# A change to a kernel

A Trainium2 kernel in raw Bass. Each change is traced through the code before it is run; then its result is given, and at the end why.

## The inputs

From the reference program:

~~~python
D_MODEL = 2048
BATCH = 1
SEQ = 256
DEPTH = 1
HEAD_DIM = 64
D_MIX = D_MODEL
N_MIX_HEADS = D_MIX // HEAD_DIM
N_CONV_GROUPS = N_MIX_HEADS // 4
N_FOX_HEADS = (N_MIX_HEADS - N_CONV_GROUPS) // 2
N_NSA_HEADS = N_MIX_HEADS - N_CONV_GROUPS - N_FOX_HEADS
NSA_GROUP = 4
N_NSA_KV = N_NSA_HEADS // NSA_GROUP
D_FOX = N_FOX_HEADS * HEAD_DIM
D_NSA = N_NSA_HEADS * HEAD_DIM
D_NSA_KV = N_NSA_KV * HEAD_DIM
D_CONV = N_CONV_GROUPS * HEAD_DIM
IN_SPLITS = (D_FOX, D_FOX, D_FOX, N_FOX_HEADS,
             D_NSA, D_NSA_KV, D_NSA_KV, D_NSA_KV, D_NSA_KV, D_NSA_KV, D_NSA_KV, 3 * N_NSA_HEADS,
             D_CONV, D_CONV)
D_IN = sum(IN_SPLITS)
D_FF = 4 * D_MODEL
Q_BLOCK = 128
CMP_LEN = 32
CMP_STRIDE = 16
SEL_LEN = 64
N_SEL = 16
WINDOW = 512
CONV_WIDTH = 31
N_BUCKETS = 32
MAX_DISTANCE = 128
EPS = 1e-6
NEG = -1e30
BIG = 1e9
kernel_name = "hybrid_fox_nsa_conformer_adaln_trunk"
_drawn_inputs = setup_inputs
def setup_inputs(seed: int = 0) -> dict:
    key = jax.random.key(seed)
    ks = jax.random.split(key, 24)
    n = jax.random.normal
    f32 = jnp.float32
    L, Dh = CMP_LEN, HEAD_DIM
    return {
        "x": n(ks[0], (BATCH, SEQ, D_MODEL), f32),
        "c": n(ks[1], (BATCH, D_MODEL), f32),
        "w_mod": n(ks[2], (DEPTH, D_MODEL, 6 * D_MODEL), f32) * (0.5 * D_MODEL ** -0.5),
        "b_mod": n(ks[3], (DEPTH, 6 * D_MODEL), f32) * 0.02,
        "norm1_g": 1.0 + 0.05 * n(ks[4], (DEPTH, D_MODEL), f32),
        "w_in": n(ks[5], (DEPTH, D_MODEL, D_IN), f32) * D_MODEL ** -0.5,
        "b_f": jax.random.uniform(ks[6], (DEPTH, N_FOX_HEADS), f32, 3.0, 6.0),
        "w_cmp_k": n(ks[7], (DEPTH, L, Dh, Dh), f32) * (L * Dh) ** -0.5,
        "w_cmp_v": n(ks[8], (DEPTH, L, Dh, Dh), f32) * (L * Dh) ** -0.5,
        "pos_cmp": n(ks[9], (DEPTH, L, Dh), f32) * 0.5,
        "conv_w": n(ks[10], (DEPTH, CONV_WIDTH, D_CONV), f32) * CONV_WIDTH ** -0.5,
        "conv_b": n(ks[11], (DEPTH, D_CONV), f32) * 0.02,
        "conv_ln_g": 1.0 + 0.05 * n(ks[12], (DEPTH, D_CONV), f32),
        "conv_ln_b": n(ks[13], (DEPTH, D_CONV), f32) * 0.02,
        "w_out": n(ks[14], (DEPTH, D_MIX, D_MODEL), f32) * D_MIX ** -0.5,
        "norm2_g": 1.0 + 0.05 * n(ks[15], (DEPTH, D_MODEL), f32),
        "w_mlp1": n(ks[16], (DEPTH, D_MODEL, D_FF), f32) * D_MODEL ** -0.5,
        "w_mlp2": n(ks[17], (DEPTH, D_FF, D_MODEL), f32) * D_FF ** -0.5,
        "rel_bias": n(ks[18], (N_BUCKETS, N_NSA_HEADS), f32) * 0.5,
        "final_g": 1.0 + 0.05 * n(ks[19], (D_MODEL,), f32),
    }
def setup_inputs(seed=0):
    import zlib
    import numpy as np
    out = dict(_drawn_inputs(seed))
    spreads = {}
    factors = {'norm1_g': 6.885,
     'b_f': 4.004,
     'conv_b': 29.718,
     'conv_ln_g': 24.863,
     'conv_ln_b': 62.929,
     'rel_bias': 2.702,
     'norm2_g': 4.973,
     'pos_cmp': 3.029}
    for name, (base, spread) in spreads.items():
        noise = np.random.default_rng([zlib.crc32(name.encode()), seed]).standard_normal(out[name].shape)
        drawn = base * np.exp(spread * noise) if base else spread * noise
        out[name] = __import__('jax').numpy.asarray(drawn.astype(out[name].dtype))
    for name, factor in factors.items():
        out[name] = (out[name] * factor).astype(out[name].dtype)
    return out
~~~

## The kernel

This version passes the check below. Parts that the changes do not touch are left out, as marked.

~~~python
import math
from contextlib import ExitStack
import numpy as np
import concourse.bass as bass
from concourse import mybir
P = 128
D = 2048
S = 256
TT = S // P
KT = D // P
FF = 4 * D
HD = 64
NFOX = 12
NNSA = 12
# ... lines 15 to 22 left out
GW = 512
# ... lines 24 to 28 left out
QUARTERS = 4
HALVES = 8
# ... lines 31 to 60 left out
G_OUT = N_IN
G_MLP = G_OUT + 4
# ... lines 63 to 71 left out
FOX_STEPS = NFOX + 1
# ... lines 73 to 79 left out
OUT_PAIR = (1, 0, 2, 3)
EARLY_PAIR = (None, None, 1, 0)
OUT_END = [last_half(i, range(8)) for i in range(4)]
EARLY_END = [last_half(i, range(3)) for i in range(4)]
LAST_OUT = IN_HALVES + OUT_HALVES - 1
BY_TILE = 4
RAW_B = (1, 2, 3)
PRE_ITEMS = 4
# ... lines 88 to 98 left out
NSA_TURN = NSA_SLOT + AHEAD
# ... lines 100 to 118 left out
def pairs(step):
    first, count, t = (0, NFOX, step) if step < FOX_STEPS else (NFOX, 2 * NNSA, step - FOX_STEPS)
# ... lines 121 to 145 left out
FIRST_UP += [(i, j) for j in range(4, 8) for i in range(4)]
UP_PAIR = (0, 1, 2, 3)
END_ORDER = (4, 5, 6, 7, 0, 1, 2, 3)
# ... lines 149 to 154 stand in the diff
def view(ap, dims, shift=0):
    return bass.AP(ap.tensor, ap.offset + shift, [list(ap.ap[0])] + [list(d) for d in dims])
def build(nc, x_d, c_d, wmod_d, bcol_d, bmod_d, n1_d, n2_d, fg_d, main_d, tail_d, bf_d, wck_d, wcv_d, pos_d,
          convw_d, convb_d, lng_d, lnb_d, rel_d, onehot_d, out_d):
# ... lines 159 to 164 stand in the diff
            return where.enter_context(nc.sbuf_tensor(name, shape, dt))
        def sem(name):
            return ctx.enter_context(nc.semaphore(name))
        raw = [sb(f"raw{i}", [P, 4 * GW]) for i in range(4)]
        w_hi = [sb(f"w_hi{i}", [P, 2 * GW], f32r) for i in range(4)]
# ... lines 170 to 175 stand in the diff
        tri = sb("tri", [P, P])
        causal = sb("causal", [P, S])
        neg_id = sb("neg_id", [P, NFOX])
# ... lines 179 to 216 left out
        def at(name, start, shape, dt=f32):
            return nc.alloc_sbuf_tensor_at(name, shape, dt, offset=arena_at + start)
        def in_hold(name, start, shape, dt=f32):
            return nc.alloc_sbuf_tensor_at(name, shape, dt, offset=hold_at + start)
        K = 1024
# ... lines 222 to 254 left out
        f_split = at("f_split", AT_XN + 20 * K, [P, 3 * P], f32r)
        fox_hi = at("fox_hi", 0, [P, 6, S], f32r)
        fox_lo = at("fox_lo", 6 * K, [P, 6, S], f32r)
# ... lines 258 to 263 stand in the diff
        xn2 = at("xn2", 48 * K, [P, TT, D])
        late = at("late", 48 * K, [P, 2, D])
        late_raw = [at(f"late_raw{i}", start, [P, D]) for i, start in enumerate((0, 8 * K, 32 * K, 40 * K))]
        h2_f = [at(f"h2_f{i}", 64 * K + 2 * K * i, [P, 2 * S]) for i in range(2)]
        upd = at("upd", 64 * K, [P, TT * GW])
        relu = at("relu", 64 * K, [P, 4 * S])
        u_hi = at("u_hi", 0, [P, KT, S], f32r)
# ... lines 271 to 276 stand in the diff
        rstd_b = in_hold("rstd_b", 30 * K, [P, S])
        p_cmp_t = z_t[:, 21:24, :]
        var_b, root_b, inv_b, newton_b = (conv_in[:, i, 0:S] for i in range(4))
        quad = [ctx.enter_context(nc.psum_tensor(f"quad{i}", [P, 4 * GW], f32)) for i in range(2)]
        pair = [quad[i // 2][:, i % 2 * 2 * GW:(i % 2 + 1) * 2 * GW] for i in range(4)]
# ... lines 282 to 293 left out
        raw_full = [sem(f"raw_full{i}") for i in range(4)]
        mod_full = [sem(f"mod_full{i}") for i in range(2)]
        late_full = [sem(f"late_full{i}") for i in range(4)]
        hi_done = sem("hi_done")
        lo_done = sem("lo_done")
        pe_half = sem("pe_half")
        evac_act = sem("evac_act")
        evac_dve = sem("evac_dve")
# ... lines 302 to 314 left out
        raw_ps = sem("raw_ps")
# ... lines 316 to 322 left out
        xn_ok = sem("xn_ok")
        xn_act = sem("xn_act")
        late_ok = sem("late_ok")
        last_sum = sem("last_sum")
# ... lines 327 to 336 left out
        u_ready = sem("u_ready")
        dve_c = sem("dve_c")
# ... lines 339 to 383 left out
        up_used = sem("up_used")
        up_square = sem("up_square")
# ... lines 386 to 390 left out
        x2_sum = sem("x2_sum")
        fg_in = sem("fg_in")
        y_gain = sem("y_gain")
# ... lines 394 to 400 stand in the diff
            by_feature = bank[:, :].rearrange("p (k t) -> p k t", k=4)
            if g == CA:
                return [(conv_in[:, :, CONV_W - 1:], by_feature)]
            if g == CG:
                return [(conv_y[:, :, :], by_feature)]
            by_token = bank[:, :].rearrange("p (t n) -> p t n", t=TT)
# ... lines 407 to 435 left out
        def _(sp):
            def weights(g, q):
                sp.wait_ge(lo_done, (g - 1) * 8 + 2 * q + 2)
                sp.dma_start(raw[q][:, :], main_d[g * 4 + q, :, :]).then_inc(raw_full[q], 16)
            def modulation(m, slot):
                sp.wait_ge(mod_step, m)
                sp.dma_start(mod_raw[slot][:, :], wmod_d[m, :, :]).then_inc(mod_full[slot], 16)
            def late_modulation(j):
                if j >= LATE_SLOTS:
                    sp.wait_ge(mod_step, MOD_LATE + j - LATE_SLOTS + 2)
                dst, full, _ = late_buffer(j)
# ... lines 447 to 455 left out
            def early_modulation(m, steps):
                sp.wait_ge(mod_step, steps)
                dst, full, _ = mod_buffer(m)
# ... lines 459 to 473 left out
            def small_loads():
# ... lines 475 to 479 left out
                for dst, src in loads:
                    sp.dma_start(dst, src).then_inc(small_in, 16)
            def next_quarter(r):
                sp.wait_ge(lo_done, 2 * (r - 4) + 2)
                g, q = IN_QUARTERS[r] if r < N_IN_Q else (None, None)
                if g == TL:
                    sp.dma_start(raw[r % 4][:, 0:4 * TAIL], tail_d[q, :, :]).then_inc(raw_full[r % 4], 16)
                else:
                    sp.dma_start(raw[r % 4][:, :], main_d[r, :, :]).then_inc(raw_full[r % 4], 16)
# ... lines 489 to 491 left out
            for turn, (half, _) in enumerate(TURNS):
# ... lines 493 to 502 left out
                if turn == X2_TURN:
                    sp.wait_ge(mt_ps, 6)
                    for tt in range(TT):
                        sp.dma_start(x2[:, tt, 0:2 * GW], x_d[tt * P:(tt + 1) * P, 0:2 * GW]).then_inc(x2_in, 16)
                    late_modulation(3)
                if turn == NSA_TURN + 12:
                    sp.wait_ge(pe_half, max(EARLY_END[2:] + [last_half(i, range(3)) for i in range(2)]))
                    late_modulation(2)
            sp.wait_ge(x2_sum, 3)
            sp.wait_ge(pe_half, IN_HALVES + OUT_HALVES - 3)
            late_modulation(4)
            late_modulation(5)
            m = MOD_LATE + LATE_SLOTS
            def mlp_loads(q):
# ... lines 517 to 523 stand in the diff
                    weights(G_MLP + n // 8 + 1, n // 2 % 4)
                for _ in range(LATE_LOADS.get(n, 0)):
                    late_modulation(m - MOD_LATE)
                    m += 1
# ... lines 528 to 537 stand in the diff
                        sp.wait_ge(done, 2 * tt + n + 1)
                        cols = slice(*parts[n])
                        sp.dma_start(out_d[tt * P:(tt + 1) * P, cols], y_out[tt][:, cols]).then_inc(y_out_s, 16)
            sp.wait_ge(y_out_s, 8 * 16)
        @block.gpsimd
        def _(pool):
# ... lines 544 to 567 left out
            nc.gpsimd.memset(bias_p[:, :], NEG).then_inc(consts, 1)
            def compressed_zeros():
                pool.wait_ge(pe_half, IN_HALVES)
                pool.wait_ge(mt_ps, 3)
# ... lines 572 to 577 stand in the diff
                    for i in (2, 3):
                        pool.wait_ge(early_scaled, i - 1)
                        pool.dma_start(early[i - 2][:, :].rearrange("p (t n) -> p t n", t=TT),
                                       x_d[:, i * GW:(i + 1) * GW].rearrange("(t p) n -> p t n", p=P),
                                       accum_op=ALU.add).then_inc(early_x, 16)
                a = acc[1 - s]
                pool.wait_ge(mod_step, (1, MOD_G2 + 1)[s])
# ... lines 585 to 590 stand in the diff
            act.wait_ge(c_in, 16)
            A(c_tmp[:, :], c_col[:, :], ACT.Sigmoid).then_inc(c_sig, 1)
            def sqrt_table(n):
# ... lines 594 to 604 left out
            for n in range(2):
                act.wait_ge(c_ps, n + 1)
                cols = slice(n * (D // 2), (n + 1) * (D // 2))
                A(acc[0][:, cols], quad[0][:, cols], ACT.Copy).then_inc(c_row, 1)
# ... lines 609 to 611 left out
            def scale_x(half):
                act.wait_ge(rstd_ok, 1)
                cols = slice(half * (D // 2), (half + 1) * (D // 2))
                for tt in range(TT):
                    A(x_a[:, tt, cols], x_a[:, tt, cols], ACT.Copy, scale=rstd[:, tt:tt + 1]).then_inc(xn_ok, 1)
            def copy_x(b):
                act.wait_ge(xt_ps, b + 1)
                A(xn_t[:, 2 * b:2 * b + 2, :], aux[b % 2][:, :].rearrange("p (k t) -> p k t", k=2),
                  ACT.Copy).then_inc(xt_ok, 1)
            def weight_hi(g, j, width=GW, end=False):
                act.wait_ge(raw_full[j // 2], (g + 1) * 16)
                dst = end_hi[j - 4] if end else w_hi[j % 4]
# ... lines 624 to 629 stand in the diff
                act.wait_ge(col_ok, b + 1)
                act.wait_ge(xt_ok, b + 1)
                if b >= 2:
# ... lines 633 to 637 left out
                A(act_hi[:, 2 * b:2 * b + 2, :], h_f[b % 2][:, :].rearrange("p (k t) -> p k t", k=2), ACT.Copy)\
                    .then_inc(h_hi, 1)
            def bias_rows():
                act.wait_ge(consts, 1)
                act.wait_ge(bias_ps, 1)
                A(bias_p[:, P - 1:P - 1 + S], aux[3][0:NNSA, 0:S], ACT.Copy, scale=SCALE).then_inc(bias_row, 1)
                act.wait_ge(bias_row, 1)
                act.dma_start(bias_scratch[:, :], bias_p[:, :]).then_inc(bias_out, 16)
            def copy_result(u):
                act.wait_ge(pe_half, UNIT_END[u])
# ... lines 648 to 717 left out
            for turn, (half, step) in enumerate(TURNS):
# ... lines 719 to 735 left out
                if step is not None:
                    scored, transposed, _ = pairs(step)
# ... lines 738 to 768 left out
                if turn in (NSA_TURN - PRE_ITEMS + 1, NSA_TURN - PRE_ITEMS + 2):
                    part = turn - NSA_TURN + PRE_ITEMS - 1
# ... lines 771 to 822 left out
            def normalized(b):
# ... lines 824 to 826 left out
                else:
                    act.wait_ge(xt_ps, KT // 2 + b - KT // 4 + 1)
                    A(late_tile(b), aux[b % 2][:, :], ACT.Copy).then_inc(late_ok, 1)
            def first_relu(i):
                if i:
                    act.wait_ge(u_ready, i)
                A(relu[:, :], pair[UP_PAIR[i]][:, :], ACT.Relu).then_inc(up_used, 1)
            def copy_rest(q, i):
                act.wait_ge(u_ready, q * 4 + i)
                banks = quad[i % 2][:, :].rearrange("p (m h t) -> p m h t", m=4, h=2)
                A(relu[:, :].rearrange("p (k t) -> p k t", k=4), banks[:, :, 1, :], ACT.Copy).then_inc(up_copy, 1)
            def cast_up(q, i):
                act.wait_ge(up_square, q * 4 + (i - 3))
# ... lines 840 to 842 left out
            for n in range(4, 8 * HALVES):
# ... lines 844 to 849 left out
                for i in range(4):
                    if n == relu_half(i):
                        act.wait_ge(pe_half, G_MLP * 8 + 28 + i + 1)
                        first_relu(i)
                weight_hi(G_MLP + n // 8, n % 8)
            def mlp_quarter(q, final=False):
                for i in range(8):
                    g = q * 8 + (G_MLP + i)
                    for j in range(HALVES):
                        if j == 4 and 1 <= i <= 4:
                            act.wait_ge(pe_half, g * 8)
# ... lines 861 to 866 stand in the diff
                        if final and (i, j) == (5, 2):
                            act.wait_ge(pe_mod, 5)
                            for cg in range(4):
                                A(acc[0][:, cg * GW:(cg + 1) * GW], aux[cg][:, :], ACT.Copy)\
# ... lines 871 to 876 stand in the diff
                            squares(2, 2, SUMS - 1, mod_raw)
            with act.Fori(1, QUARTERS - 1) as q:
                mlp_quarter(q)
            mlp_quarter(QUARTERS - 1, final=True)
# ... lines 881 to 895 left out
        def _(pe):
            mm = nc.tensor.matmul
            def feature_rows(par, j, k, kk, begin, end):
                for m in range(4):
                    out = pair[par][:, m * S:(m + 1) * S]
                    cols = slice(kk * GW + m * P, kk * GW + (m + 1) * P)
                    hi, lo = w_hi[j % 4][:, cols], w_lo[j % 4][:, cols]
# ... lines 903 to 906 left out
            def merged_rows(par, j, k, kk, begin, end):
                for m in range(4):
                    out = quad[par][:, m * GW:(m + 1) * GW]
                    cols = slice(kk * GW + m * P, kk * GW + (m + 1) * P)
                    mm(out, w_hi[j % 4][:, cols], act_both[:, k, :, :].rearrange("p h t -> p (h t)"),
                       start=begin, stop=False, skip_group_check=True)
                    last = mm(out[:, 0:S], w_lo[j % 4][:, cols], act_hi[:, k, :], start=False, stop=end,
                              skip_group_check=True)
                return last
            def token_rows(par, j, k, kk, a_hi, a_lo, begin, end, width=GW, tiles=range(TT), weights=None):
                for tt in tiles:
                    out = pair[par][:, tt * GW:tt * GW + width]
                    cols = slice(kk * width, (kk + 1) * width)
# ... lines 920 to 928 stand in the diff
                    pe.wait_ge(lo_done, g * 8 + (j + 1))
                    for kk in range(2):
                        k = 2 * j + kk
                        last = merged_rows(par, j, k, kk, k == 0, k == KT - 1)
                    last.then_inc(pe_half, 1)
            def down_group(q, cg, gates=False):
                g = q * 8 + (G_MLP + 4 + cg)
                for j in range(HALVES):
                    if gates and j == 6:
                        pe.wait_ge(up_used, 4 * QUARTERS)
                        pe.wait_ge(mod_step, 6 * KT + 1)
                        rows(0, [aux[n][:, :] for n in range(4)])
                    pe.wait_ge(u_ready, q * 4 + (j // 2 + 1))
                    pe.wait_ge(lo_done, g * 8 + (j + 1))
# ... lines 943 to 948 stand in the diff
                for tt in range(TT):
                    for n, j in enumerate(END_ORDER):
                        if tt == 0:
                            pe.wait_ge(u_ready, (QUARTERS - 1) * 4 + (j // 2 + 1))
                            pe.wait_ge(lo_done, g * 8 + (n + 1))
                        weights = (w_hi[j], w_lo[j]) if j < 4 else (end_hi[j - 4], end_lo[j - 4])
# ... lines 955 to 959 left out
            def half_in(n):
                u, j = HALF_AT[n]
                g, q0, nq, at, opened, closed = UNITS[u]
                if j == 0 and opened and BEFORE[u] is not None:
                    if BEFORE[u] in COPIED:
                        pe.wait_ge(evac_act, COPIED.index(BEFORE[u]) + 1)
                    else:
                        pe.wait_ge(evac_add, ADDED.index(BEFORE[u]) + 1)
                pe.wait_ge(h_ready, 2 * q0 + j + 1)
                pe.wait_ge(lo_done, n + 1)
                for kk in range(2):
                    k = 4 * q0 + 2 * j + kk
                    begin = opened and j == kk == 0
                    end = closed and j == 2 * nq - 1 and kk == 1
# ... lines 974 to 977 left out
                last.then_inc(pe_half, 1)
# ... lines 979 to 989 left out
            def x_transposes(b):
                pe.wait_ge(xn_ok, TT if b < KT // 4 else 2 * TT)
# ... lines 992 to 1003 left out
            def half_out(n, tiles=range(TT)):
# ... lines 1005 to 1020 left out
                hi, lo = (fox_hi, fox_lo) if j < 3 else (nsa_hi, nsa_lo) if j < 6 else (conv_hi, conv_lo)
                for kk in range(2):
                    begin = kk == 0 and (j == 0 or i >= 2 and j == 6)
                    end = kk == 1 and n + 1 in (OUT_END[i], EARLY_END[i] if i >= 2 else None)
# ... lines 1025 to 1267 left out
            def first_half():
                pe.wait_ge(first_hi, 2 * TT)
                pe.wait_ge(lo_done, G_MLP * 8 + 1)
                for k in range(2):
                    for m in range(4):
                        out = pair[UP_PAIR[0]][:, m * S:(m + 1) * S]
                        cols = slice(k * GW + m * P, k * GW + (m + 1) * P)
                        mm(out, w_hi[0][:, cols], act_hi[:, k, :], start=k == 0 and m % 2 == 0, stop=False,
                           skip_group_check=True)
                        mm(out, w_lo[0][:, cols], act_hi[:, k, :], start=False, stop=False, skip_group_check=True)
                pe.wait_ge(h2_ready, 1)
                for k in range(2):
                    for m in range(4):
                        out = pair[UP_PAIR[0]][:, m * S:(m + 1) * S]
                        cols = slice(k * GW + m * P, k * GW + (m + 1) * P)
                        last = mm(out, w_hi[0][:, cols], act_lo[:, k, :], start=False, stop=False,
                                  skip_group_check=True)
                last.then_inc(pe_half, 1)
            def first_up():
# ... lines 1287 to 1290 left out
                pe.wait_ge(evac_dve, 4)
                first_half()
                for n, (i, j) in enumerate(FIRST_UP):
# ... lines 1294 to 1304 left out
                    pe.wait_ge(lo_done, G_MLP * 8 + n + 1)
                    for kk in range(2):
                        k = 2 * j + kk
                        last = feature_rows(UP_PAIR[i], n, k, kk, k == 0, k == KT - 1)
                    last.then_inc(pe_half, 1)
# ... lines 1310 to 1316 stand in the diff
            for cg in range(4):
                pe.wait_ge(up_used, cg + 1)
                down_group(0, cg)
# ... lines 1320 to 1327 stand in the diff
                if cg == 2:
                    pe.wait_ge(gate_row, 8)
                down_group(QUARTERS - 1, cg, cg == 0)
            last_down_group()
        @block.vector
        def _(dve):
# ... lines 1334 to 1336 left out
            def link(ins):
                ins.then_inc(dve_c, 1)
                chain[0] += 1
                dve.wait_ge(dve_c, chain[0])
            def weight_lo(g, j, width=GW, last=None):
                dve.wait_ge(hi_done, g * 8 + ((j if last is None else last) + 1))
                end = last is not None and j >= 4
                hi, lo = (end_hi[j - 4], end_lo[j - 4]) if end else (w_hi[j % 4], w_lo[j % 4])
                TTn(lo[:, 0:2 * width], block_half(raw, j, width), hi[:, 0:2 * width].bitcast(f32), ALU.subtract)\
                    .then_inc(lo_done, 1)
# ... lines 1347 to 1352 left out
            def modulation_row(m, k, gate, src, full, arrivals, first=False):
# ... lines 1354 to 1358 left out
                STT(out, src[:, :], c_act[:, bass.ds(k, 1)], out, ALU.mult, ALU.add).then_inc(mod_step, 1)
# ... lines 1360 to 1365 left out
            def scale_shift(first, count, done, gain, at):
# ... lines 1367 to 1369 left out
                STT(scale_h[:, at:at + count], view(m_sum[:, cols], [[2, count]], 1), 1.0, gain[:, at:at + count],
                    ALU.add, ALU.mult).then_inc(col_ok, 1)
# ... lines 1372 to 1458 left out
            def outputs(unit):
# ... lines 1460 to 1463 left out
                bank = view(o_bank, [[4 * HD, TT], [HD, 4], [1, HD]])
# ... lines 1465 to 1498 left out
            def mix_lo(n):
                dve.wait_ge(mt_hi, n + 1)
                hi, lo, k = (fox_hi, fox_lo, 2 * n) if n < 3 else (nsa_hi, nsa_lo, 2 * n - 6)
# ... lines 1502 to 1517 left out
            def last_residual(tt):
                cols = slice(3 * GW, 4 * GW)
                bank = bank3[OUT_PAIR[3]]
# ... lines 1521 to 1577 left out
            for turn, (half, step) in enumerate(TURNS):
# ... lines 1579 to 1585 left out
                if step is not None:
                    scored, _, summed = pairs(step)
# ... lines 1588 to 1621 left out
                if turn == F_SLOT + AHEAD:
# ... lines 1623 to 1627 left out
                    for base in (0, HD):
                        sums, rest = spare[base:base + NFOX, 0:3 * P], base + HD // 2
# ... lines 1630 to 1733 left out
            TS(xn2[:, 0, NORM_LATE], x2[:, 0, NORM_LATE], rstd[:, 0:1], None, ALU.mult).then_inc(xn_ok, 1)
            def first_square(i):
                tiles = slice(4 * i, 4 * i + 4)
                r3 = relu[:, :].rearrange("p (k t) -> p k t", k=4)
                dve.wait_ge(up_used, i + 1)
                TTn(relu[:, :], relu[:, :], relu[:, :], ALU.mult).then_inc(u_step, 1)
                dve.wait_ge(u_step, 2 * i + 1)
                v.tensor_copy(u_hi[:, tiles, :], r3).then_inc(u_step, 1)
                dve.wait_ge(u_step, 2 * i + 2)
                TTn(u_lo[:, tiles, :], r3, u_hi[:, tiles, :].bitcast(f32), ALU.subtract).then_inc(u_ready, 1)
            def up_sum(q, i):
# ... lines 1745 to 1747 left out
                TTn(r3, r3, banks[:, :, 0, :], ALU.add).then_inc(up_used, 1)
                dve.wait_ge(up_used, q * 4 + (i + 1))
                STT(relu[:, :], relu[:, :], 0.0, relu[:, :], ALU.max, ALU.mult).then_inc(up_square, 1)
            def up_rest(q, i):
                tiles = slice(4 * i, 4 * i + 4)
                dve.wait_ge(u_cast, q * 4 + (i - 3))
                TTn(u_lo[:, tiles, :], relu[:, :].rearrange("p (k t) -> p k t", k=4),
                    u_hi[:, tiles, :].bitcast(f32), ALU.subtract).then_inc(u_ready, 1)
            def down_sum(q, cg, first=False):
                cols = slice(cg * GW, (cg + 1) * GW)
                dve.wait_ge(pe_half, q * 64 + 8 * (G_MLP + 4 + cg + 1))
                if first:
                    v.tensor_copy(y[:, :, cols], bank3[cg]).then_inc(evac_dve, 1)
# ... lines 1761 to 1767 stand in the diff
                    cols = slice(cg * GW, (cg + 1) * GW)
                    link(TTn(y[:, :, cols], y[:, :, cols], view(acc[0][:, cols], [[0, TT], [1, GW]]), ALU.mult))
                    TTn(x2[:, :, cols], x2[:, :, cols], y[:, :, cols], ALU.add).then_inc(x2_sum, 1)
                    yield
# ... lines 1772 to 1777 stand in the diff
                TTn(x2[:, :, cols], x2[:, :, cols], upd3, ALU.add).then_inc(x2_sum, 1)
                dve.wait_ge(x2_sum, 8 + cg + 1)
                TTn(y[:, :, cols], x2[:, :, cols], view(acc[1][:, cols], [[0, TT], [1, GW]]), ALU.mult)\
# ... lines 1781 to 1802 stand in the diff
                            gate2_row(q, i)
            def gate2_row(q, i, first=False):
                modulation_row(q * 4 + (5 * KT + i), q * 4 + i, 1, mod_raw[i % 2], mod_full[i % 2],
                               q * 32 + 16 * (MOD_USES[MOD_LATE - 2] + 3 + i // 2 + 1), first)
# ... lines 1807 to 1809 left out
            for n in range(4, 8 * HALVES):
# ... lines 1811 to 1817 left out
                if n % 8 == 4 and n // 8 >= 5:
                    down_sum(0, n // 8 - 5, first=True)
                weight_lo(G_MLP + n // 8, n % 8)
                if n in LATE_MODS:
                    j = LATE_AHEAD + LATE_MODS.index(n)
                    modulation_column(MOD_LATE + j, *late_buffer(j))
                if n in LATE_SCALE:
                    at, count, done = LATE_SCALE[n]
# ... lines 1826 to 1835 stand in the diff
                dve.wait_ge(x2_sum, SUMS - 1)
                for n in range(2):
                    cols, bank = end_half(n), slice(n * (GW // 2), (n + 1) * (GW // 2))
                    link(TTn(upd3[:, tt, bank], bank3[3][:, tt, bank], acc[0][:, cols], ALU.mult))
                    TTn(x2[:, tt, cols], x2[:, tt, cols], upd3[:, tt, bank], ALU.add).then_inc(end_sum, 1)
                cols = slice(3 * GW, 4 * GW)
                dve.wait_ge(end_sum, 2 * tt + 2)
                TTn(y[:, tt, cols], x2[:, tt, cols], acc[1][:, cols], ALU.mult).then_inc(y_gain, 1)
            def last_rms(tt):
# ... lines 1845 to 1848 left out
                STT(mean_sq[:, at], ssq_end[:, tt, 1:2], 1.0 / D, part_ms[:, at], ALU.mult, ALU.add).then_inc(dve_ms, 1)
# ... lines 1850 to 1867 left out
def blocks(w):
    n = w.shape[1] // GW
    return w.reshape(4, 4, P, n, GW).transpose(3, 0, 2, 1, 4).reshape(n * 4, P, 4 * GW)
def by_partition(a, tiles):
    return np.ascontiguousarray(np.asarray(a).reshape(tiles, P).T)
def kernel(x, c, w_mod, b_mod, norm1_g, w_in, b_f, w_cmp_k, w_cmp_v, pos_cmp, conv_w, conv_b, conv_ln_g,
# ... lines 1874 to 1888 left out
    at = dict(zip(names, np.split(w_in, np.cumsum(sizes)[:-1], axis=1)))
# ... lines 1890 to 1895 left out
    w1, w2 = np.asarray(w_mlp1)[0], np.asarray(w_mlp2)[0]
    w_o = blocks(np.asarray(w_out)[0]).reshape(16, P, 2, 2 * GW).transpose(0, 2, 1, 3).reshape(32, P, 2 * GW)
    w_o = w_o[[8 * i + j for i, j in OUT_ITEMS]].reshape(16, 2, P, 2 * GW).transpose(0, 2, 1, 3).reshape(16, P, 4 * GW)
    w_i = np.stack([quarters[g][q] for g, q in IN_QUARTERS])
    w_i[:4] = w_i[:4].reshape(4, P, 2, 2 * GW).transpose(2, 0, 1, 3).reshape(4, 2, P, 2 * GW).transpose(0, 2, 1, 3)\
        .reshape(4, P, 4 * GW)
    stream = [w_i, w_o]
    first_up = blocks(w1[:, :D]).reshape(16, P, 2, 2 * GW).transpose(0, 2, 1, 3).reshape(32, P, 2 * GW)
# ... lines 1904 to 1910 stand in the diff
        "c": by_partition(c, KT),
        "w_mod": np.concatenate([w_h1, mod[:, g1].reshape(KT, P, D), w_h2, mod[:, g2].reshape(KT, P, D)]),
        "b_mod_cols": np.concatenate([b_h1, b_h2], axis=1),
# ... lines 1914 to 1916 left out
        "final_g": np.asarray(final_g).reshape(1, D),
        "w_main": np.concatenate(stream),
# ... lines 1919 to 1943 left out
~~~

## The check

Each version is built for the chip and then run in the instruction-level simulator with its race detector on. The run must end, and the outputs must be finite and agree with the reference within bounds. A version can fail by a data race, a semaphore race, a deadlock, NaN or inf, wrong values, a read of memory that it has not written, or a refusal by the build. The simulator fills memory that was never written with NaN and refuses most reads of bytes that still belong to an earlier tile. The race detector takes semaphore waits and drains, with what follows from them, as order. Queue order serves between TensorE's matmuls and transposes, except in the row-tile case below; on another engine it does not order a compute instruction's write after an earlier compute instruction's read, whatever the distance. It also counts as data races, when nothing orders them, two engines on one PSUM bank and 32-partition quadrant, reads included; two matmuls from different row tiles of one tiling mode into one bank and quadrant; and two Pool instructions in which different Q7 cores both read or both write the same 16 partitions, the cores being counted from each operand's start partition. A wait on an engine's compute instruction covers its earlier compute instructions. Most reads of SBUF or PSUM bytes last written under another tensor's name are refused, padding included.

## Change 1, to the kernel above

~~~diff
--- before.py
+++ after.py
@@ -149,6 +149,12 @@
 LATE_SCALE = {6: (8, 2, MOD_LATE + 4), 12: (10, 2, MOD_LATE + 8), 18: (12, 2, MOD_LATE + 12), 24: (14, 2, MOD_G2)}
 LATE_H = {13: 4, 17: 5, 21: 6, 26: 7}
 G2_ROW_AT = (42, 47, 53, 59)
+HW = GW // 2
+SPLIT_HALVES = (1, 3, 5)
+N_SPLIT = len(SPLIT_HALVES)
+SPLIT_QUARTERS = range(1, QUARTERS - 1)
+def split_of(cg, j):
+    return cg * N_SPLIT + SPLIT_HALVES.index(j)
 def relu_half(i):
     return 32 + 2 * i
 H_AT = {12: 2, 20: 3, 27: 4, 33: 5, 39: 6, 45: 7}
@@ -159,6 +165,7 @@
     f32, f32r = mybir.dt.float32, mybir.dt.float32r
     ALU, ACT, AX = mybir.AluOpType, mybir.ActivationFunctionType, mybir.AxisListType
     bias_scratch = nc.dram_tensor("bias_scratch", (NNSA, BPAD), f32, kind="Internal").ap()
+    x2_scratch = nc.dram_tensor("x2_scratch", (P, TT * D), f32, kind="Internal").ap()
     ctx = ExitStack()
     with ctx:
         def sb(name, shape, dt=f32, where=ctx):
@@ -170,6 +177,7 @@
         w_lo = [sb(f"w_lo{i}", [P, 2 * GW], f32r) for i in range(4)]
         mod_raw = [sb(f"mod_raw{i}", [P, D]) for i in range(2)]
         acc = [sb(f"acc{i}", [P, D]) for i in range(2)]
+        acc_at, mod_at = nc.sbuf_base - 4 * D, nc.sbuf_base - 16 * D
         ident = sb("ident", [P, P])
         ones = sb("ones", [P, P])
         ones_conv = sb("ones_conv", [P, P])
@@ -258,6 +266,7 @@
         conv_hi = at("conv_hi", 38 * K, [P, CT, S], f32r)
         conv_lo = in_hold("conv_lo", 28 * K, [P, CT, S], f32r)
         early = [at("early2", 32 * K, [P, TT * GW]), sb("early3", [P, TT * GW])]
+        early_at = nc.sbuf_base - 4 * TT * GW
         p_cmp = at("p_cmp", AT_XN, [P, TT, NNSA, 32])
         s_cmp = at("s_cmp", AT_XN + 3 * K, [P, TT, NNSA, 16])
         x2 = at("x2", 16 * K, [P, TT, D])
@@ -271,6 +280,15 @@
         u_lo = at("u_lo", 32 * K, [P, KT, S], f32r)
         y = at("y", 48 * K, [P, TT, D])
         y_out = [raw[i] for i in range(2)]
+        def split_parts(name, starts, width):
+            sums = [nc.alloc_sbuf_tensor_at(f"{name}_sum{i}", [P, width], f32, offset=start + 4 * width)
+                    for i, start in enumerate(starts)]
+            hi, lo = ([nc.alloc_sbuf_tensor_at(f"{name}_{part}{i}", [P, width], f32r, offset=start + 4 * width * n)
+                       for i, start in enumerate(starts)] for n, part in enumerate(("hi", "lo")))
+            return sums, hi, lo
+        shared = at("shared", 16 * K, [P, 4, 2 * GW])
+        t_sum, t_hi, t_lo = split_parts("t", [mod_at + 4 * D * i for i in range(2)], 2 * GW)
+        s_sum, s_hi, s_lo = split_parts("s", [early_at, acc_at, acc_at + 8 * GW], GW)
         end_hi = [in_hold(f"end_hi{i}", 4 * K * i, [P, 2 * GW], f32r) for i in range(4)]
         end_lo = [in_hold(f"end_lo{i}", 16 * K + 4 * K * i, [P, 2 * GW], f32r) for i in range(4)]
         x_r = {b: in_hold(f"x_r{b}", (22 + 2 * b) * K, [P, 2 * S]) for b in RAW_B}
@@ -394,7 +412,20 @@
         y_ok = sem("y_ok")
         y_ok_act = sem("y_ok_act")
         y_out_s = sem("y_out_s")
+        x2_saved = sem("x2_saved")
+        x2_back = sem("x2_back")
+        shared_zero = sem("shared_zero")
+        shared_used = sem("shared_used")
+        s_made = sem("s_made")
+        s_cast = sem("s_cast")
+        s_split = sem("s_split")
+        t_step = sem("t_step")
+        t_made = sem("t_made")
+        t_cast = sem("t_cast")
+        t_done = sem("t_done")
         N_SMALL = 7
+        def half_end(q, i, j):
+            return (q * 8 + (G_MLP + i)) * 8 + (j + 1)
         def block_half(tensor, j, width):
             return tensor[(j // 2) % 4][:, (j % 2) * 2 * width:(j % 2 + 1) * 2 * width]
         def results_of(g, bank):
@@ -517,7 +548,13 @@
                 for i in range(8):
                     for r in range(4):
                         weights(q * 8 + (G_MLP + i), r)
-                        if i < 4 and r == 1:
+                        if q == QUARTERS - 1 and (i, r) == (3, 3):
+                            sp.wait_ge(shared_used, 1)
+                            sp.dma_start(x2[:, :, :].rearrange("p t n -> p (t n)"), x2_scratch[:, :])\
+                                .then_inc(x2_back, 16)
+                        if i < 4 and r == 3:
+                            if i < 2:
+                                sp.wait_ge(pe_half, half_end(q, -1, SPLIT_HALVES[-1]))
                             modulation(q * 4 + (5 * KT + i), i % 2)
             for n in range(8 * HALVES):
                 if n % 2 and n // 2 + 4 < 4 * HALVES:
@@ -528,10 +565,15 @@
                 if n in (25, 26) + G2_ROW_AT[0:2]:
                     modulation(m, m % 2)
                     m += 1
-            sp.wait_ge(evac_dve, 4)
+                if n == 20:
+                    sp.wait_ge(x2_sum, 4)
+                    sp.wait_ge(last_sum, 1)
+                    sp.dma_start(x2_scratch[:, :], x2[:, :, :].rearrange("p t n -> p (t n)")).then_inc(x2_saved, 16)
+            for q in SPLIT_QUARTERS:
+                mlp_loads(q)
+            sp.wait_ge(pe_half, half_end(QUARTERS - 1, -1, SPLIT_HALVES[-1]))
             sp.dma_start(acc[1][:, :], fg_d.to_broadcast([P, D])).then_inc(fg_in, 16)
-            with sp.Fori(1, QUARTERS) as q:
-                mlp_loads(q)
+            mlp_loads(QUARTERS - 1)
             for tt in range(TT):
                 for n in range(2):
                     for parts, done in ((DVE_PARTS, y_ok), (ACT_PARTS, y_ok_act)):
@@ -572,6 +614,12 @@
                 for dst, value in ((k_cmp[:, :, :], 0.0), (v_cmp_t[:, :, :], 0.0), (v_cmp[:, :, :], 0.0),
                                    (s_cmp[:, :, :, :], NEG), (p_cmp[:, :, :, 16:32], 0.0)):
                     nc.gpsimd.memset(dst, value).then_inc(zeros, 1)
+            def shared_zeros():
+                pool.wait_ge(x2_saved, 16)
+                pool.wait_ge(xn_ok, 2 * TT + 1)
+                pool.wait_ge(xn_act, 1)
+                pool.wait_ge(raw_ps, len(RAW_B))
+                nc.gpsimd.memset(shared[:, :, :], 0.0).then_inc(shared_zero, 1)
             for s in range(2):
                 if s:
                     compressed_zeros()
@@ -585,6 +633,8 @@
                 nc.gpsimd.memset(a[:, :], 0.0).then_inc(acc_zero, 1)
                 pool.wait_ge(acc_zero, s + 1)
                 pool.dma_start(a[0:1, :], bmod_d[s:s + 1, :]).then_inc(acc_init[s], 16)
+                if s:
+                    shared_zeros()
         @block.scalar
         def _(act):
             A = nc.scalar.activation
@@ -624,6 +674,18 @@
                 if not end and not (isinstance(g, int) and g == 0 and j < 4):
                     act.wait_ge(pe_half, g * 8 + j - 3)
                 A(dst[:, 0:2 * width], block_half(raw, j, width), ACT.Copy).then_inc(hi_done, 1)
+            def split_hi(q, i, j):
+                g = q * 8 + (G_MLP + i)
+                act.wait_ge(raw_full[j // 2], (g + 1) * 16)
+                act.wait_ge(pe_half, g * 8 + j - 3)
+                A(w_hi[j % 4][:, HW:4 * HW], block_half(raw, j, GW)[:, HW:4 * HW], ACT.Copy).then_inc(hi_done, 1)
+            def combined_hi(q, i, j):
+                n = split_of(i - 4, j)
+                act.wait_ge(t_made, q * 4 * N_SPLIT + (n + 1 - 4 * N_SPLIT))
+                A(t_hi[n % 2][:, :], t_sum[n % 2][:, :], ACT.Copy).then_inc(t_cast, 1)
+            def sums_hi(q, i):
+                act.wait_ge(s_made, q * N_SPLIT + (i + 1 - N_SPLIT))
+                A(s_hi[i][:, :], s_sum[i][:, :], ACT.Copy).then_inc(s_cast, 1)
             def weight_hi_in(n):
                 weight_hi(n // 8, n % 8, TAIL if n < IN_HALVES and UNITS[HALF_AT[n][0]][0] == TL else GW)
             def scale_shift(b):
@@ -861,6 +923,8 @@
                             copy_rest(q, i - 1)
                         if j == 6 and 1 <= i <= 4:
                             cast_up(q, i - 1)
+                        if j == 7 and 1 <= i <= N_SPLIT and not final:
+                            sums_hi(q, i - 1)
                         if final and (i, j) in ((6, 3), (6, 7)):
                             n = ((6, 3), (6, 7)).index((i, j))
                             squares(2, n, SUMS - 3 + n, mod_raw)
@@ -871,6 +935,9 @@
                                     .then_inc(gate_row, 1)
                         if final and i == 7:
                             weight_hi(g, END_ORDER[j], end=END_ORDER[j] >= 4)
+                        elif i >= 4 and j in SPLIT_HALVES and not final:
+                            split_hi(q, i, j)
+                            combined_hi(q, i, j)
                         else:
                             weight_hi(g, j)
                         if final and (i, j) == (7, 7):
@@ -920,9 +987,9 @@
                     hi, lo = weights if weights else (w_hi[j % 4], w_lo[j % 4])
                     hi, lo = hi[:, cols], lo[:, cols]
                     t_hi, t_lo = a_hi[:, k, tt * P:(tt + 1) * P], a_lo[:, k, tt * P:(tt + 1) * P]
-                    mm(out, t_hi, hi, start=begin, stop=False)
-                    mm(out, t_hi, lo, start=False, stop=False)
-                    last = mm(out, t_lo, hi, start=False, stop=end)
+                    mm(out, t_hi, hi, start=begin, stop=False, skip_group_check=True)
+                    mm(out, t_hi, lo, start=False, stop=False, skip_group_check=True)
+                    last = mm(out, t_lo, hi, start=False, stop=end, skip_group_check=True)
                 return last
             def up_group(g, par):
                 for j in range(HALVES):
@@ -943,6 +1010,44 @@
                     for kk in range(2):
                         k = 2 * j + kk
                         last = token_rows(cg, j, k, kk, u_hi, u_lo, k == 0, k == KT - 1)
+                    last.then_inc(pe_half, 1)
+            def split_half(q, cg, j):
+                n = split_of(cg, j)
+                first, last = j == SPLIT_HALVES[0], j == SPLIT_HALVES[-1]
+                bank = quad[cg % 2]
+                plain, mixed = ([bank[:, (4 * h + m) * HW:(4 * h + m + 1) * HW] for m in range(4)] for h in range(2))
+                b11, b21, b22 = ((w_hi[j % 4][:, m * HW:(m + 1) * HW], w_lo[j % 4][:, m * HW:(m + 1) * HW])
+                                 for m in range(1, 4))
+                t1, t3, t2, t4 = ((t_hi[n % 2][:, m * HW:(m + 1) * HW], t_lo[n % 2][:, m * HW:(m + 1) * HW])
+                                  for m in range(4))
+                a11, a12, a22 = ((u_hi[:, 2 * j + k, tt * P:(tt + 1) * P], u_lo[:, 2 * j + k, tt * P:(tt + 1) * P])
+                                 for tt, k in ((0, 0), (0, 1), (1, 1)))
+                s1, s3, s2, s4 = ((s_hi[j // 2][:, m * P:(m + 1) * P], s_lo[j // 2][:, m * P:(m + 1) * P])
+                                  for m in range(4))
+                def product(out, a, b, begin=False):
+                    mm(out, a[0], b[0], start=begin, stop=False, skip_group_check=True)
+                    mm(out, a[0], b[1], start=False, stop=False, skip_group_check=True)
+                    return mm(out, a[1], b[0], start=False, stop=last, skip_group_check=True)
+                pe.wait_ge(s_split, q * N_SPLIT + (j // 2 + 1 - N_SPLIT))
+                product(mixed[0], a11, b11, first)
+                product(plain[0], a12, b21)
+                product(plain[1], s4, b22)
+                pe.wait_ge(t_done, q * 4 * N_SPLIT + (n + 1 - 4 * N_SPLIT))
+                product(mixed[1], s2, t2)
+                product(mixed[2], s1, t1, first)
+                product(mixed[3], s3, t3)
+                return product(plain[2], a22, t4)
+            def split_group(q, cg):
+                g = q * 8 + (G_MLP + 4 + cg)
+                for j in range(HALVES):
+                    pe.wait_ge(u_ready, q * 4 + (j // 2 + 1))
+                    pe.wait_ge(lo_done, g * 8 + (j + 1))
+                    if j in SPLIT_HALVES:
+                        last = split_half(q, cg, j)
+                    else:
+                        for kk in range(2):
+                            k = 2 * j + kk
+                            last = token_rows(2 * (cg % 2), j, k, kk, u_hi, u_lo, k == 0, k == KT - 1)
                     last.then_inc(pe_half, 1)
             def last_down_group():
                 g = N_GROUPS - 1
@@ -1310,7 +1415,7 @@
             def mlp_up(q):
                 with pe.Fori(0, 2) as i:
                     for par in range(2):
-                        pe.wait_ge(evac_dve, q * 4 + (2 + 2 * par))
+                        pe.wait_ge(evac_dve, q * 4 + (3 + par))
                         pe.wait_ge(up_used, q * 4 + i * 2 + (par - 1))
                         up_group(q * 8 + i * 2 + (G_MLP + par), par)
             first_up()
@@ -1320,8 +1425,11 @@
             with pe.Fori(1, QUARTERS - 1) as q:
                 mlp_up(q)
                 for cg in range(4):
-                    pe.wait_ge(up_used, q * 4 + (3 + cg // 2))
-                    down_group(q, cg)
+                    if cg < 2:
+                        pe.wait_ge(up_used, q * 4 + (3 + cg))
+                    else:
+                        pe.wait_ge(evac_dve, q * 4 + (4 + cg - 1))
+                    split_group(q, cg)
             mlp_up(QUARTERS - 1)
             for cg in range(3):
                 pe.wait_ge(up_used, (QUARTERS - 1) * 4 + (3 + cg // 2))
@@ -1761,7 +1869,70 @@
                 else:
                     dve.wait_ge(evac_dve, q * 4 + (cg + 1))
                     TTn(y[:, :, cols], y[:, :, cols], bank3[cg], ALU.add).then_inc(evac_dve, 1)
+            def split_sum(q, cg):
+                cols = slice(cg * GW, (cg + 1) * GW)
+                bank = quad[cg % 2]
+                dve.wait_ge(pe_half, half_end(q, 4 + cg, HALVES - 1))
+                dve.wait_ge(shared_zero, 1)
+                TTn(shared[:, cg, :], shared[:, cg, :], bank[:, 2 * GW:4 * GW], ALU.add)
+                TTn(y[:, :, cols], y[:, :, cols], bank[:, 0:2 * GW].rearrange("p (t n) -> p t n", t=TT), ALU.add)\
+                    .then_inc(evac_dve, 1)
+            def token_sums(q, i):
+                dve.wait_ge(up_square, q * 4 + (i - 3))
+                r4 = relu[:, :].rearrange("p (k t) -> p k t", k=4)
+                a11, a21, a12, a22 = (r4[:, 2 + k, tt * P:(tt + 1) * P] for k, tt in ((0, 0), (0, 1), (1, 0), (1, 1)))
+                s1, s3, s2, s4 = (s_sum[i][:, m * P:(m + 1) * P] for m in range(4))
+                link(TTn(s1, a21, a22, ALU.add))
+                TTn(s3, a11, a21, ALU.subtract)
+                link(TTn(s2, s1, a11, ALU.subtract))
+                TTn(s4, a12, s2, ALU.subtract).then_inc(s_made, 1)
+            def sums_lo(q, i):
+                dve.wait_ge(s_cast, q * N_SPLIT + (i + 1 - N_SPLIT))
+                TTn(s_lo[i][:, :], s_sum[i][:, :], s_hi[i][:, :].bitcast(f32), ALU.subtract).then_inc(s_split, 1)
+            def weight_sums(q, i, j):
+                n = split_of(i - 4, j)
+                g = q * 8 + (G_MLP + i)
+                dve.wait_ge(raw_full[j // 2], (g + 1) * 16)
+                if j < SPLIT_HALVES[2]:
+                    if i > 4:
+                        dve.wait_ge(pe_half, half_end(q, i - 1, j + 2))
+                else:
+                    dve.wait_ge(pe_half, half_end(q, i, SPLIT_HALVES[0]))
+                half = block_half(raw, j, GW)
+                t1, t3, t2, t4 = (t_sum[n % 2][:, m * HW:(m + 1) * HW] for m in range(4))
+                link(TTn(view(t_sum[n % 2][:, :], [[HW, 2], [1, HW]]), view(half, [[3 * HW, 2], [1, HW]]),
+                         view(half, [[-HW, 2], [1, HW]], HW), ALU.subtract))
+                link(TTn(t2, half[:, 3 * HW:4 * HW], t1, ALU.subtract))
+                TTn(t4, half[:, 2 * HW:3 * HW], t2, ALU.subtract).then_inc(t_made, 1)
+            def split_lo(q, i, j):
+                n = split_of(i - 4, j)
+                g = q * 8 + (G_MLP + i)
+                dve.wait_ge(hi_done, g * 8 + (j + 1))
+                TTn(w_lo[j % 4][:, HW:4 * HW], block_half(raw, j, GW)[:, HW:4 * HW],
+                    w_hi[j % 4][:, HW:4 * HW].bitcast(f32), ALU.subtract).then_inc(lo_done, 1)
+                dve.wait_ge(t_cast, q * 4 * N_SPLIT + (n + 1 - 4 * N_SPLIT))
+                TTn(t_lo[n % 2][:, :], t_sum[n % 2][:, :], t_hi[n % 2][:, :].bitcast(f32), ALU.subtract).then_inc(t_done, 1)
+            def shared_sums():
+                parts = shared[:, :, :].rearrange("p g (m n) -> p g m n", m=4)
+                m1, m6, m5, m7 = (parts[:, :, m, :] for m in range(4))
+                y4 = y[:, :, :].rearrange("p t (g n) -> p t g n", g=4)
+                link(TTn(m6, m6, m1, ALU.add))
+                yield
+                link(TTn(m7, m7, m6, ALU.add))
+                yield
+                link(TTn(y4[:, 0, :, :], y4[:, 0, :, :], shared[:, :, 0:GW], ALU.add))
+                yield
+                y5 = y4.rearrange("p t g (h n) -> p t g h n", h=2)
+                link(TTn(y5[:, 1, :, :, :], y5[:, 1, :, :, :], view(shared[:, :, :], [[2 * GW, 4], [0, 2], [1, HW]], 3 * HW),
+                         ALU.add))
+                yield
+                last = y5[:, :, :, 1, :]
+                TTn(last, last, view(shared[:, :, :], [[0, TT], [2 * GW, 4], [1, HW]], 2 * HW), ALU.add)\
+                    .then_inc(shared_used, 1)
+                dve.wait_ge(shared_used, 1)
+                yield
             def gate_y():
+                dve.wait_ge(x2_back, 16)
                 dve.wait_ge(gate_row, 8)
                 dve.wait_ge(evac_dve, 4 + 4 * (QUARTERS - 1))
                 for cg in range(4):
@@ -1772,6 +1943,7 @@
             def down_last(cg):
                 cols = slice(cg * GW, (cg + 1) * GW)
                 done = 4 * QUARTERS + cg + 1
+                dve.wait_ge(fg_in, 16)
                 dve.wait_ge(pe_half, 8 * (N_GROUPS - 4 + cg + 1))
                 gated(bank3[cg], acc[0], cols, 8 + cg)
                 dve.wait_ge(evac_dve, done)
@@ -1781,22 +1953,39 @@
                     .then_inc(y_gain, 1)
             def mlp_quarter(q, final=False):
                 gating = gate_y()
+                sharing = shared_sums()
                 for i in range(8):
                     for j in range(HALVES):
+                        split = not final and i >= 4 and j in SPLIT_HALVES
+                        if not final and i >= 4 and j + 1 in SPLIT_HALVES[0:2]:
+                            weight_sums(q, i, j + 1)
+                        if split and j == SPLIT_HALVES[2]:
+                            weight_sums(q, i, j)
+                        if final and (i, j) in ((0, 6), (1, 2), (1, 4), (2, 2), (2, 4)):
+                            next(sharing)
                         if final and (i, j) in ((6, 0), (6, 4), (7, 6)):
                             down_last(((6, 0), (6, 4), (7, 6)).index((i, j)))
                         if j == 4 and i >= 5 and not final:
-                            down_sum(q, i - 5)
+                            split_sum(q, i - 5)
                         if j == 4 and i == 0:
-                            down_sum(q - 1, 3, isinstance(q, int) and q == 1)
+                            if q == 1:
+                                down_sum(0, 3, True)
+                            else:
+                                split_sum(q - 1, 3)
                         if j == 5 and 1 <= i <= 4:
                             up_sum(q, i - 1)
+                        if j == 6 and 1 <= i <= N_SPLIT and not final:
+                            token_sums(q, i - 1)
                         if j == 6 and 1 <= i <= 4:
                             up_rest(q, i - 1)
+                        if j == 7 and 1 <= i <= N_SPLIT and not final:
+                            sums_lo(q, i - 1)
                         if final and (i, j) in ((5, 4), (5, 5), (5, 6), (5, 7)):
                             next(gating)
                         if final and i == 7:
                             weight_lo(N_GROUPS - 1, END_ORDER[j], last=j)
+                        elif split:
+                            split_lo(q, i, j)
                         else:
                             weight_lo(q * 8 + (G_MLP + i), j)
                         if i < 4 and j == 3:
@@ -1826,10 +2015,8 @@
                     scale_shift(KT + at, count, done, n2, at)
                 if n in G2_ROW_AT:
                     gate2_row(0, G2_ROW_AT.index(n), n == G2_ROW_AT[0])
-            mlp_quarter(1)
-            with dve.Fori(2, QUARTERS - 1) as q:
+            for q in SPLIT_QUARTERS:
                 mlp_quarter(q)
-            dve.wait_ge(fg_in, 16)
             mlp_quarter(QUARTERS - 1, final=True)
             def last_rows(tt):
                 dve.wait_ge(end_tile, tt + 1)
@@ -1904,7 +2091,13 @@
     first_up = first_up[[8 * i + j for i, j in FIRST_UP]].reshape(16, 2, P, 2 * GW).transpose(0, 2, 1, 3)
     stream += [first_up.reshape(16, P, 4 * GW), blocks(w2[:D])]
     for q in range(1, QUARTERS):
-        stream += [blocks(w1[:, q * D:(q + 1) * D]), blocks(w2[q * D:(q + 1) * D])]
+        down = blocks(w2[q * D:(q + 1) * D])
+        if q in SPLIT_QUARTERS:
+            down = down.reshape(4, 8 // 2, P, 2, 4, HW)
+            for j in SPLIT_HALVES:
+                down[:, j // 2, :, j % 2] = down[:, j // 2, :, j % 2][:, :, [1, 0, 2, 3]]
+            down = down.reshape(16, P, 4 * GW)
+        stream += [blocks(w1[:, q * D:(q + 1) * D]), down]
     w_cmp = [np.asarray(w)[0].reshape(2, CMP_STRIDE, HD, HD).transpose(0, 2, 1, 3) for w in (w_cmp_k, w_cmp_v)]
     host = {
         "x": np.asarray(x).reshape(S, D),
~~~

### Trace

1. Hunks in order.
 - Constants and `split_of`: 3 split halves per column group, quarters 1 and 2.
 - `x2_scratch` in DRAM.
 - `acc_at`, `mod_at`, `early_at`: addresses of existing tensors.
 - `t_*` over `mod_raw`, `s_*` over `early3` and `acc[1]`, `shared` over `x2`.
 - Eleven semaphores and `half_end`.
 - SP: `mod_raw` loads moved to r == 3, `x2` saved and restored, `fg_d` loaded later.
 - Pool: `shared_zeros`.
 - ACT: `split_hi`, `combined_hi`, `sums_hi`.
 - PE: `split_half`, `split_group`, new waits in `mlp_up`.
 - DVE: `split_sum`, `token_sums`, `weight_sums`, `shared_sums`, unrolled quarters.
 - Host: two HW pieces swapped in split halves.

2. Algebra. The host order `[1, 0, 2, 3]` gives the pieces b12, b11, b21, b22. `weight_sums` forms pieces 0 and 3 minus pieces 1 and 0: t1 = b12-b11, t3 = b22-b12. Then t2 = b22-t1 and t4 = b21-t2. Tokens: s1 = a21+a22, s3 = a11-a21, s2 = s1-a11, s4 = a12-s2. The direct outputs are C11 += a12 b21, C12 += s4 b22, C21 += a22 t4. `shared_sums` gives C11 += M1, C12 += M1+M6+M5, C21 += M1+M6+M7, C22 += M1+M6+M7+M5. This is Winograd's form with t4's sign turned, so the values are right. Token tiles: i = 1 reads r4 tiles 2 and 3, global 6 and 7, and j = 3 reads 2j = 6 and 7. These agree.

3. Do the PSUM flags clear a partial sum? `mixed[0]` starts bank 2 of the quad and `mixed[1]` follows with clear bits; `mixed[2]` starts bank 3 before `mixed[3]`. The plain banks start at k == 0. The Trainium skill's PSUM page says a first matmul clears the whole bank's bits and a later one overwrites where they are clear, so both mixed pairs begin correctly. Later split halves carry begin False.

4. Overlays. D = 2048, so each `mod_raw` is 8192 B. The four tensors ending at `sbuf_base` take 16*D = 32768 B, so `mod_at` is `mod_raw[0]`. `t_hi` occupies 0..4095 and `t_sum`/`t_lo` 4096..8191. Each `s` set takes 4096 B; two fill `acc[1]`. The in-place `t_lo = t_sum - t_hi` writes under the new name, which PE reads; the next `t_sum` is written before it is read.

5. Is a t buffer rewritten under PE? n = 3 (cg 1, j 1) replaces n = 1 (cg 0, j 3), and the wait is `half_end(q, i - 1, j + 2)`, half 3. At j = 3 the wait is on half 5; at j = 5 on half 1 of the same group. For i = 4, `mod_raw`'s reader is the gate row at (3,3), and the `link` in `token_sums` at (3,6) covers it. The next `mod_raw` loads wait for the previous group's half 5, later than the last uses n = 10 and 11.

6. s buffers. Quarter 2's first `token_sums` is at (1,6), after `split_sum(1, 3)` at (0,4) waited for quarter 1's last half. `fg_d` waits for `half_end(3, -1, 5)`, after PE's last s use, and `down_last` waits `fg_in`.

7. PE waits. After quarter q, group cg, `evac_dve` is 4 + 4q + cg + 1. cg = 2 waits 4q+5, which is cg 0 in the same quad; cg = 3 waits 4q+6, cg 1. In `mlp_up`, par 0 waits 4q+3, the previous quarter's cg 2, and par 1 waits 4q+4, its cg 3. The quads are free in each case.

8. Deadlock? DVE at (7,0) needs PE cg 2 half 3; that needs cg 0 evacuated, done at (5,4). DVE at (4,5) needs PE group 4 half 1, whose `up_used`, `s_split` and `t_done` came at (3,5), (1,7) and (4,1). DVE at final (3,3) needs modulation 3, behind SP's wait for `shared_used`, which the fifth `next` at (2,4) raises. No cycle.

9. x2 and shared. SP saves after `x2_sum` 4 and `last_sum`; Pool then waits `x2_saved`, `xn_ok`, `xn_act`, `raw_ps`. Which earlier lines raise some of these is left out. The reload follows `shared_used`, and `gate_y` waits `x2_back`.

10. DVE on `shared`. Across quarters, the same cg columns are rewritten after many `link` waits, so quarter 2 reading quarter 1 is ordered. What about the last write? In the final quarter at (0,4), `split_sum(2, 3)` issues `TTn(shared[:, 3, :], ...)` with no increment, then the `y` add with `evac_dve` to 16. At (0,6) `next(sharing)` runs `TTn(m6, m6, m1)`, which reads `shared[:, 3, 0:512]`, and has no wait in front.

11. Does a wait between close it? Only `weight_lo(g, 4)` and `weight_lo(g, 5)` lie there, waiting `hi_done` g*8+5 and g*8+6. ACT's `weight_hi(g, 5)` waits `raw_full[2]`, loaded after the previous group's `lo_done`, and `pe_half` g*8+2. PE's second half in that group waits `lo_done` g*8+2, raised before (0,4), and `evac_dve` 3*4+3 = 15. Fifteen is cg 2; cg 3 is 16. Only par 1 waits for 16, and its halves come later. `gate2_row` is at (0,3), too early. The `link` inside `shared_sums` waits after the read.

12. Does queue order help? The skill's VectorE page says the DRAIN does not make a same-engine read-after-write safe and calls for a semaphore, though it also says one intervening op removed the stale read in measurement. Three VectorE ops stand between here, so silicon might return right values, but the detector takes waits and drains as order. `down_sum` has `dve.wait_ge(evac_dve, q * 4 + (cg + 1))` before it reads `y`; `split_sum` and the first `shared_sums` step have none.

13. Remaining operands. `split_sum` takes one PSUM input. The three-free-dimension adds fit the tensor_tensor layout, and the step -HW stays inside the half. Nothing else fails on the printed lines.

14. Weighing: values, banks and progress hold. One dependency stays open on every schedule: the unwaited read of `shared[:, 3, :]` at final (0,6) after the write at (0,4). The forecast is a data race on VectorE. The doubt is whether the detector accepts a read-after-write in queue order at that distance.

Verdict before the run: it fails with a data race (chance of passing: 35 in 100).

### Result

The version failed with a data race.

~~~text
RaceCondition: Single-core race (core 0)
READ(shared_108) without proper synchronization with prior op WRITE(shared_108) which is DVE instruction #1036, but this READ is only synchronized with DVE instructions through #1032.
Prior Instruction I-10865 : DVE TensorTensor wait:S[shared_zero]>=1 out=[dt.float32@shared_108_set+3072:[[4096, 128], [1, 1024]]] in=[dt.float32@shared_108_set+3072:[[4096, 128], [1, 1024]], dt.float32@quad1_set+1024:[[2048, 128], [1, 1024]]] op=AluOpType.add 
Current Instruction I-10871 : DVE TensorTensor out=[dt.float32@shared_108_set+256:[[4096, 128], [1024, 4], [1, 256]]] in=[dt.float32@shared_108_set+256:[[4096, 128], [1024, 4], [1, 256]], dt.float32@shared_108_set:[[4096, 128], [1024, 4], [1, 256]]] op=AluOpType.add  update:S[dve_c]++1
~~~

## Trying a fix

Steps 10 to 12 found this fault. Prior write I-10865, VectorE #1036, is `split_sum(2, 3)` on `shared[:, 3, :]`; current read I-10871 is the first `m6` add, ordered only through #1032. Waiting for `evac_dve` 16, raised by the following `y` add, supplies the order.

~~~diff
--- before.py
+++ after.py
@@ -1917,4 +1917,5 @@
                 m1, m6, m5, m7 = (parts[:, :, m, :] for m in range(4))
                 y4 = y[:, :, :].rearrange("p t (g n) -> p t g n", g=4)
+                dve.wait_ge(evac_dve, 4 + 4 * (QUARTERS - 1))
                 link(TTn(m6, m6, m1, ALU.add))
                 yield
~~~

The `y` add that brings `evac_dve` to 16 follows the `shared` write on VectorE, so the wait covers both, and it also orders the later `y` reads. Both precede it at (0,4), so no deadlock arises. Earlier quarters have `link` waits between their uses. What remains is a fault hidden behind the stop, in the `x2` reload, the final residual or the numerical bounds; none is visible in the printed lines, so a pass is likely. Chance of passing: 85 in 100.

The patched version passed the check.

The run confirms that the pair is ordered and that the check passes with that wait alone; it was not made on a chip. The patch cures the fault: at 16, `evac_dve` also covers `shared[:, 3, :]`. Nothing of the change is given up; VectorE only holds the `m6` add until the `y` add has ended. `split_sum` itself needed no extra wait, as `link` waits separate its uses of one column group.

## Why change 1 failed

By the check's stated rule, waits and drains give order; VectorE's queue alone does not give it here. Before the change, `gate_y` waited for `evac_dve` before reading the sums in `y`.

On a chip the harm is unclear. The Trainium skill's VectorE page calls for a semaphore, yet one intervening op removed the stale read in its measurement; here three intervene.

The trace in hindsight. The forecast was right. Steps 10 and 11 decided it: they found the write at (0, 4) and the read at (0, 6) and followed `hi_done`, `raw_full`, `pe_half` and `evac_dve` back without finding cover. Step 9 rested on left-out lines for some increments. The result settles step 14's doubt: the detector does not take VectorE queue order for a read after a write at that distance. The patched version's pass supports steps 2 to 8 on values, overlays and progress in the simulator, since the patch leaves those lines alone. It does not settle what a chip would read.

To carry over. When a change has VectorE write bytes that a later VectorE instruction reads, as with the buffers of a split accumulation, check that a wait or a drain, directly or through what follows from it, covers the last write before the first read. A `link` whose wait follows that read does not cover it.
